# A change to a kernel

A Trainium2 kernel in raw Bass. Each change is traced through the code before it is run; then its result is given, and at the end why.

## The inputs

From the reference program:

~~~python
D_MODEL = 1024
BATCH = 1
SEQ = 512
DEPTH = 2
D_MIX = D_MODEL
POOL_WINDOWS = (2, 4, 8, 16)
POOL_GROUPS = len(POOL_WINDOWS)
POOL_WIDTH = D_MIX // 4
POOL_CH = POOL_WIDTH // POOL_GROUPS
SG_HEADS = 4
SG_WIDTH = D_MIX // 4
SG_DIM = SG_WIDTH // SG_HEADS
SG_CHUNK = 128
MLA_HEADS = 8
MLA_WIDTH = D_MIX - POOL_WIDTH - SG_WIDTH
V_DIM = MLA_WIDTH // MLA_HEADS
QK_NOPE = 64
QK_ROPE = 32
Q_LORA = D_MODEL // 4
KV_LORA = D_MODEL // 8
ROPE_THETA = 10000.0
Q_BLOCK = 128
ATTN_SCALE = (QK_NOPE + QK_ROPE) ** -0.5
IN_SPLITS = (POOL_WIDTH,
             POOL_WIDTH + SG_WIDTH,
             POOL_WIDTH + 2 * SG_WIDTH,
             POOL_WIDTH + 2 * SG_WIDTH + Q_LORA,
             POOL_WIDTH + 2 * SG_WIDTH + Q_LORA + KV_LORA)
N_IN = POOL_WIDTH + 2 * SG_WIDTH + Q_LORA + KV_LORA + QK_ROPE
N_EXPERTS = 64
TOP_K = 8
N_EXPERT_GROUPS = 8
TOPK_GROUPS = 4
EXPERT_FF = D_MODEL // 4
SHARED_FF = EXPERT_FF
ROUTED_SCALE = 2.5
EXPERT_BLOCK = 128
EPS = 1e-6
~~~

The reference program's inputs, by name, type and shape:

~~~text
x: float32 [1, 512, 1024]
c: float32 [1, 1024]
positions: int32 [1, 512]
w_ada: float32 [2, 1024, 6144]
b_ada: float32 [2, 6144]
w_in: float32 [2, 1024, 1184]
w_pool: float32 [2, 4, 64, 64]
pool_scale: float32 [2, 256]
w_spatial: float32 [2, 4, 128, 128]
b_spatial: float32 [2, 4, 128]
g_q: float32 [2, 256]
w_uq: float32 [2, 256, 768]
g_kv: float32 [2, 128]
w_ukv: float32 [2, 128, 1024]
w_out: float32 [2, 1024, 1024]
w_router: float32 [2, 1024, 64]
router_bias: float32 [2, 64]
w_gate: float32 [2, 64, 1024, 256]
w_up: float32 [2, 64, 1024, 256]
w_down: float32 [2, 64, 256, 1024]
ws_gate: float32 [2, 1024, 256]
ws_up: float32 [2, 1024, 256]
ws_down: float32 [2, 256, 1024]
final_gain: float32 [1024]
~~~

## The kernel

This version passes the check below. Parts that the changes do not touch are left out, as marked.

~~~python
from contextlib import ExitStack
import numpy as np
import concourse.bass as bass
from concourse import mybir
ALU = mybir.AluOpType
ACT = mybir.ActivationFunctionType
AX = mybir.AxisListType.X
F32 = mybir.dt.float32
F32R = mybir.dt.float32r
BF16 = mybir.dt.bfloat16
I32 = mybir.dt.int32
U32 = mybir.dt.uint32
P = 128
D = 1024
DC = D // P
T = 512
TJ = T // P
# ... lines 18 to 27 left out
E, TOPK, NG, PER_G, TOPG = 64, 8, 8, 8, 4
FF = 256
# ... lines 30 to 44 left out
def lay_constants():
# ... lines 46 to 55 left out
    put("ident", np.eye(P))
# ... lines 57 to 61 left out
    for g, w in enumerate(WINDOWS):
# ... lines 63 to 106 left out
def trunk(nc, ins, out, scratch):
# ... lines 108 to 110 left out
    with stack:
# ... lines 112 to 115 left out
        def sem(name):
            return stack.enter_context(nc.semaphore(name))
# ... lines 118 to 125 left out
        ident, ones = cst("ident"), cst("ones")
# ... lines 127 to 131 left out
        hT, hT_r = sb_both(stack, "hT", [P, DC, T])
# ... lines 133 to 138 left out
        bank = [stack.enter_context(nc.psum_tensor(f"bank{i}", [P, 512], F32)) for i in range(8)]
# ... lines 140 to 164 left out
        with start_block as block:
            @block.sync
            def _(sp):
                sp.dma_start(hT[:, 0, :].bitcast(I32), positions.to_broadcast([P, T])).then_inc(s_start, 16)
# ... lines 169 to 177 left out
            def _(dve):
# ... lines 179 to 184 left out
                link(dve.tensor_copy(identb[:], ident))
                link(dve.tensor_copy(causalb[:], cst("causal")))
                ang, turns, red = hT[:, 1, :], hT[:, 2, :], hT[:, 3, :]
                link(dve.tensor_copy(red, hT[:, 0, :].bitcast(I32)))
# ... lines 189 to 252 left out
def mixer(nc, ins, l, v):
    const, cst, x, mod, cos, sin, h, hT, mixT, stat, bank, dram = (
        v[k] for k in "const cst x mod cos sin h hT mixT stat bank dram".split())
    ident, ones, identb, causalb = v["ident"], v["ones"], v["identb"], v["causalb"]
# ... lines 257 to 259 left out
    with ExitStack() as stack:
        def sb(name, shape, dt=F32):
            return stack.enter_context(nc.sbuf_tensor(name, shape, dt))
# ... lines 263 to 293 left out
        v_att = hT[:, 0:4, :].rearrange("p j (h d) -> p j h d", h=HEADS)
        probs = h[:].rearrange("p a (b n) -> p (a b) n", b=2)
        probsT = hT[:, 4:8, :]
# ... lines 297 to 331 left out
        with nc.Block() as block:
            @block.sync
            def _(sp):
# ... lines 335 to 343 left out
                for g, cols in enumerate((slice(COL_CQ, NIN), slice(0, COL_CQ))):
# ... lines 345 to 368 left out
            def _(pool):
# ... lines 370 to 375 left out
                for n, c in enumerate(CHUNKS):
# ... lines 377 to 391 left out
            def _(act):
# ... lines 393 to 428 left out
                for j in range(TJ):
                    act.wait_ge(s_vatt, j + 1)
                    act.activation(hT[:, j, :], bank[4 + j % 2][:], ACT.Copy).then_inc(s_vatte, 1)
# ... lines 432 to 497 left out
            def _(dve):
# ... lines 499 to 527 left out
                def turned_lo(j):
                    dve.wait_ge(s_hT_hi, j + 1)
                    for b in range(2):
                        i = dve.tensor_tensor(hT_r[:, 4 * b:4 * b + 4, j * P:j * P + P], bank[2 * j + b][:].rearrange("p (c t) -> p c t", c=4),
                                              hT_hi[b][:, :, j * P:j * P + P].bitcast(F32), ALU.subtract)
                    i.then_inc(s_hT, 1)
                for j in range(TJ):
                    normed(j)
                for j in range(TJ):
                    turned_lo(j)
                for n, c in enumerate(CHUNKS):
# ... lines 539 to 632 left out
            def _(pe):
# ... lines 634 to 637 left out
                for j in range(TJ):
                    pe.wait_ge(s_h, j + 1)
                    for c in range(DC):
                        i = pe.transpose(bank[2 * j + c // 4][:, (c % 4) * P:(c % 4) * P + P], h[:, j % 2, c:D:DC], ident)
                    i.then_inc(s_hTps, 1)
                def product(to, left, right, passes=((0, 0), (1, 0), (0, 1))):
                    for n, c in enumerate(CHUNKS):
# ... lines 645 to 666 left out
                for b, col in enumerate((COL_CQ, COL_CQ + P, COL_CKV)):
# ... lines 668 to 670 left out
                for b, col in enumerate((COL_CQ, COL_CQ + P, COL_CKV)):
# ... lines 672 to 687 left out
                for hd in range(SGH):
                    i = pe.transpose(bank[7][:, hd * P:hd * P + P], w_sp[:, hd, :], ident)
# ... lines 690 to 719 left out
                for m in range(2):
                    pe.wait_ge(s_biased, m + 1)
                    for j in range(TJ):
                        i = pe.transpose(bank[m][:, j * P:j * P + P], gated[:, j, 2 * m:2 * m + 2, :].rearrange("p h d -> p (h d)"), ident)
# ... lines 724 to 748 left out
                def turn(n):
# ... lines 750 to 752 left out
                    for k in range(i + 1):
                        ins_ = pe.transpose(bank[5][:, k * P:k * P + P], probs[:, n % 4, k * P:k * P + P], ident)
# ... lines 755 to 798 left out
def experts(nc, ins, l, v):
    cst, x, mod, h, hT, mixT, stat, bank, dram = (v[k] for k in "cst x mod h hT mixT stat bank dram".split())
    ident, ones, cum_pairs = v["ident"], v["ones"], v["cum_pairs"]
    h2_dram, y_dram, gathered_dma, scattered_dma = v["h2_dram"], v["y_dram"], v["gathered_dma"], v["scattered_dma"]
    SHIFT2, SCALE2, GATE2 = 3, 4, 5
    with ExitStack() as stack:
        def sb(name, shape, dt=F32):
            return stack.enter_context(nc.sbuf_tensor(name, shape, dt))
# ... lines 807 to 810 left out
        raw_gu = [sb(f"raw_gu{i}", [P, 2, DC, FF]) for i in range(2)]
        raw_d = [sb(f"raw_d{i}", [P, 2, D]) for i in range(2)] + [x[:, 0:2, :]]
        pair_gu = [hT[:].rearrange("p a n -> p (a n)").rearrange("p (k c f) -> p k c f", k=2, c=DC),
# ... lines 814 to 824 left out
        with ExitStack() as early:
            def sbe(name, shape):
                return early.enter_context(nc.sbuf_tensor(name, shape, F32))
            ws_g, ws_u, ws_d = sbe("ws_g", [P, DC, FF]), sbe("ws_u", [P, DC, FF]), sbe("ws_d", [P, 2, D])
# ... lines 829 to 835 left out
            act_sT, act_s, sil_s = sbe("act_sT", [P, 2, P]), sbe("act_s", [P, TJ, FF]), sbe("sil_s", [P, FF])
        both_hi = [v["sb_both"](stack, f"w_hi{n}", [P, 4, 2, FF]) for n in "ab"]
        hi_d, hi_d_r = v["sb_both"](stack, "w_hid", [P, 2, D])
        w_hi = [t for _, t in both_hi] + [hi_d_r]
        both_lo = [v["sb_both"](stack, f"w_lo{n}", [P, 4, 2, FF]) for n in "ab"]
# ... lines 841 to 849 left out
        act_b, sil_b = mod[:, SCALE2, 512:512 + FF], mod[:, SCALE2, 512 + FF:1024]
# ... lines 851 to 854 left out
        s_logit, s_score, s_M, s_MT, s_MTe, s_ranks, s_ranked = (sem(n) for n in "s_logit s_score s_M s_MT s_MTe s_ranks s_ranked".split())
        s_count, s_nb, s_cum, s_cume, s_tab, s_table = (sem(n) for n in "s_count s_nb s_cum s_cume s_tab s_table".split())
        s_sgu, s_ssil, s_sact, s_sT, s_sTe, s_sdown, s_sx = (sem(n) for n in "s_sgu s_ssil s_sact s_sT s_sTe s_sdown s_sx".split())
        y_part = [plain[:].rearrange("p c g f -> p (c g f)").rearrange("p (k n) -> p k n", k=2) for plain, _ in both_hi + both_lo]
        room = [raw_gu[0][:].rearrange("p g c f -> p (g c f)"), raw_gu[1][:].rearrange("p g c f -> p (g c f)"), hT[:].rearrange("p a n -> p (a n)")]
# ... lines 860 to 884 left out
        def begin():
            return group_steps(0, 0, 0, 0, 0, ((0, 0), (0, 1)))
# ... lines 887 to 905 left out
        def steps(eng, step):
            more, spare, group = spares(eng)
            def go(todo, then, prev, closed):
                known = todo + then + [None, None]
                for i, s in enumerate(todo):
                    step(s, known[i - 1] if i else prev, known[i + 1], known[i + 2], closed and i == len(todo) - 1)
            go(begin(), spare(0), None, True)
# ... lines 913 to 924 left out
        with nc.Block() as block:
            @block.sync
            def _(sp):
                sp.dma_start(w_router[:], dram("w_router", l).rearrange("o (p c) e -> p (o c) e", c=DC)).then_inc(s_w, 16)
                sp.dma_start(bias[:], dram("router_bias", l).to_broadcast([P, E])).then_inc(s_w, 16)
                sp.dma_start(ws_g[:], dram("ws_gate", l).rearrange("o (p c) f -> p (o c) f", c=DC)).then_inc(d_ws, 16)
                sp.dma_start(ws_u[:], dram("ws_up", l).rearrange("o (p c) f -> p (o c) f", c=DC)).then_inc(d_ws, 16)
                sp.dma_start(ws_d[:], dram("ws_down", l).rearrange("o (p c) n -> p (o c) n", c=2)).then_inc(d_ws, 16)
                def leading(s, k):
                    at = (bass.ds(l, 1), slice(s.side, s.side + 1))
                    if k == 0:
                        for i, w in enumerate((wg, wu)):
# ... lines 937 to 939 left out
                one, two, both = begin()
# ... lines 941 to 947 left out
                def load_one(s, k, sooner=0):
                    at = (bass.ds(l, 1), bass.ds(expert_of(sp, s.col), 1))
                    if k == 0:
                        wait(sp, lo[1], s.order - 1)
                        for i, w in enumerate((wg, wu)):
                            sp.dma_start(raw_gu[s.side][:, i], w[at].rearrange("a b (p c) f -> p (a b c) f", c=DC)).then_inc(raw_gu_in[s.side], 16)
                    else:
                        wait(sp, lo[2], s.order - sooner)
                        if s.down_at == 1:
                            sp.wait_ge(s_down, begin()[2].n + 1)
# ... lines 958 to 960 left out
                def load_two(s, last, i, k):
                    at = (bass.ds(l, 1), bass.ds(expert_of(sp, s.col + i), 1))
                    if k == 0:
                        if last is None and i == 0:
                            sp.wait_ge(s_sgu, TJ)
# ... lines 966 to 969 left out
                        for j, w in enumerate((wg, wu)):
# ... lines 971 to 1039 left out
            def _(pool):
# ... lines 1041 to 1070 left out
                    pool.wait_ge(s_sidx, s.n + 1)
                    pool.wait_ge(s_yout, s.n + 1)
                    pool.nop().then_inc(s_started, 1)
                    by_rows(s, lambda rows: pool.indirect_dma_start(
                        out=y_dram, in_=yb[s.par][0:rows], in_offset=None,
                        out_offset=bass.IndirectOffsetOnAxis(ap=sidx[s.par][0:rows, 0:1].bitcast(U32), axis=0),
                        bounds_check=bound_y, oob_is_err=False).then_inc(scattered_dma[s.par], 16))
                def scattered(half, par):
                    pool.wait_ge(scattered_dma[par], (before + half) * 16)
                    pool.nop().then_inc(s_scattered, 1)
                gather(begin()[0])
                gather(begin()[1])
                gathered(begin()[0])
                def step(s, prev, next_, after, closed):
                    if next_ is not None:
                        gathered(next_)
                    if after is not None:
                        gather(after)
                    if isinstance(s.n, int) and s.n < 2:
                        pool.nop().then_inc(s_scattered, 1)
                    else:
                        scattered(s.half, s.par)
                    if prev is not None:
                        scatter(prev)
                    if closed:
                        scatter(s)
                end = steps(pool, step)
                scattered(end, 0)
                scattered(end, 1)
                pool.reg_add(cum_pairs, cum_pairs, pool.to_reg(end))
            @block.scalar
            def _(act):
                for j in range(TJ):
                    act.wait_ge(s_hTps, j + 1)
                    for b in range(2):
                        i = act.activation(hT[:, 4 * b:4 * b + 4, j * P:j * P + P],
                                           bank[2 * (j % 2) + b][:].rearrange("p (c t) -> p c t", c=4), ACT.Copy)
# ... lines 1108 to 1117 stand in the diff
                    act.activation(act_sT[:], bank[5][:, 0:2 * P].rearrange("p (c t) -> p c t", c=2), ACT.Copy).then_inc(s_sTe, 1)
                def part_hi(k, s):
                    if k < 2:
                        act.wait_ge(raw_gu_in[s.side], (s.order - s.side) * 16 + 32)
                        act.activation(w_hi[k][:].rearrange("p c g f -> p g c f"), raw_gu[s.side][:, :, 4 * k:4 * k + 4, :], ACT.Copy).then_inc(hi[k], 1)
                    else:
                        act.wait_ge(raw_d_in[s.down_at], s.down_load * 16 + 16)
                        act.activation(w_hi[2][:], raw_d[s.down_at][:], ACT.Copy).then_inc(hi[2], 1)
                def turned(s):
                    act.wait_ge(s_turn, s.n + 1)
                    wait(act, s_gu, s.n)
                    for b in range(2):
                        i = act.activation((hbT_hi if s.kind == "one" else hbT)[:, 4 * b:4 * b + 4, :],
                                           bank_t[b][:].rearrange("p (c t) -> p c t", c=4), ACT.Copy)
                    i.then_inc(s_hb_hi, 1)
                def y_out(s):
                    act.wait_ge(s_down, s.n + 1)
                    act.wait_ge(s_scattered, s.n + 1)
# ... lines 1136 to 1148 stand in the diff
                    if alone:
                        part_hi(2, s)
                    if split:
                        if s.kind == "one":
                            act.wait_ge(s_gu_half, s.order + 1)
                            part_hi(0, next_)
                    if s.kind == "one" and prev is None and not closed:
                        act.wait_ge(s_gu_half, s.order + 1)
                        part_hi(2, s)
                    act.wait_ge(s_gu, s.n + 1)
                    wait(act, s_act, s.n)
                    act.activation(sil_b, bank_g[s.par][:, 0:FF], ACT.Silu).then_inc(s_sil, 1)
                    if split and s.kind == "one":
                        part_hi(1, next_)
                    if split and s.kind == "two":
                        part_hi(0, next_)
                    if next_ is not None and not alone:
                        turned(next_)
                    if split and s.kind == "two":
                        part_hi(1, next_)
                    if prev is not None:
                        y_out(prev)
                    for one in downs(s, prev, next_, closed):
                        part_hi(2, one)
                    act.wait_ge(s_actT, s.n + 1)
                    act.activation((actT_hi if s.kind == "one" else actT)[:], bank_a[:, 0:2 * P].rearrange("p (c t) -> p c t", c=2), ACT.Copy).then_inc(s_aT_hi, 1)
                    if alone:
                        turned(next_)
                    if closed:
                        y_out(s)
                steps(act, step)
                with act.If(l < DEPTH - 1):
                    v["first_out"](act, s_first).then_inc(s_moved, 1)
                    act.wait_ge(s_moved, 1)
                for j in range(TJ):
                    act.wait_ge(s_xout, j + 1)
# ... lines 1185 to 1188 left out
            def _(dve):
# ... lines 1190 to 1198 left out
                def shared_act(j):
                    dve.wait_ge(s_ssil, j + 1)
                    dve.tensor_tensor(act_s[:, j, :], bank[j % 2][:, FF:2 * FF], sil_s[:], ALU.mult).then_inc(s_sact, 1)
                def shared_sum(j):
                    for b in range(2):
                        dve.wait_ge(s_sdown, 2 * j + b + 1)
                        link(dve.tensor_tensor(shared_y[:, b, :], bank_s[b][:], mod[:, GATE2, 512 * b:512 * b + 512], ALU.mult))
                        dve.tensor_tensor(x[:, j, 512 * b:512 * b + 512], x[:, j, 512 * b:512 * b + 512], shared_y[:, b, :], ALU.add).then_inc(s_sx, 1)
                score, sel_score, junk, chosen, weight, left = (rt[:, k] for k in range(6))
# ... lines 1208 to 1210 left out
                dve.wait_ge(s_score, 1)
                dve.wait_ge(s_w, 32)
                link(dve.tensor_tensor(sel_score, score, bias[:].unsqueeze(1).to_broadcast([P, TJ, E]), ALU.add))
                for j in range(TJ):
                    for g in range(NG):
                        i = dve.max(top[:, j * NG + g, :], sel_score[:, j, g * PER_G:g * PER_G + PER_G])
                link(i)
                group = small[:, 0:TJ * NG].rearrange("p (j g) -> p j g", j=TJ)
                link(dve.tensor_tensor(small[:, 0:TJ * NG], top[:, :, 0], top[:, :, 1], ALU.add))
                better, ties = junk, left
                this = group.unsqueeze(3).to_broadcast(grouped)
                for j in range(TJ):
                    this, other = group[:, j, :].unsqueeze(2).to_broadcast([P, NG, NG]), group[:, j, :].unsqueeze(1).to_broadcast([P, NG, NG])
                    dve.tensor_tensor(by_group(better)[:, j], other, this, ALU.is_gt)
                    i = dve.tensor_tensor(by_group(ties)[:, j], other, this, ALU.is_equal)
                link(i)
                link(dve.tensor_tensor(ties, ties, cst("lower_group").unsqueeze(1).to_broadcast([P, TJ, E]), ALU.mult))
                link(dve.tensor_tensor(better, better, ties, ALU.add))
                keep = small[:, 32:64].rearrange("p (j g) -> p j g", j=TJ)
                link(dve.tensor_reduce(small[:, 32:64], better.rearrange("p j (g e) -> p (j g) e", g=NG), AX, ALU.add))
                link(dve.tensor_scalar(small[:, 32:64], small[:, 32:64], float(TOPG), None, ALU.is_lt))
                link(dve.tensor_scalar(small[:, 0:32], small[:, 32:64], -MASKED, MASKED, ALU.mult, ALU.add))
                def spread(a):
                    return a.rearrange("p (q o) -> p q o", o=1).to_broadcast([P, TJ * NG, PER_G])
                flat = [a.rearrange("p j (g e) -> p (j g) e", g=NG) for a in (sel_score, left)]
                link(dve.tensor_tensor(flat[0], flat[0], spread(small[:, 32:64]), ALU.mult))
                link(dve.tensor_tensor(flat[0], flat[0], spread(small[:, 0:32]), ALU.add))
                for j in range(TJ):
                    link(dve.max(top[:, j, :], sel_score[:, j, :]))
                    i = dve.match_replace(out=left[:, j, :], in_to_replace=top[:, j, :], in_values=sel_score[:, j, :], imm_value=TAKEN)
                link(i)
                dve.tensor_scalar(chosen, left, (TAKEN + MASKED) / 2, None, ALU.is_lt).then_inc(s_M, 1)
                dve.wait_ge(s_M, 1)
                link(dve.tensor_tensor(weight, score, chosen, ALU.mult))
                link(dve.tensor_reduce(small[:, 0:TJ], weight, AX, ALU.add))
                link(dve.reciprocal(small[:, 4:8], small[:, 0:TJ]))
# ... lines 1247 to 1253 stand in the diff
                dve.tensor_scalar(key, n_, float(E), cst("tie", E), ALU.mult, ALU.add)
                link(dve.scalar_tensor_tensor(out=cnt[0:E, 1, 0:E], in0=bank[5][0:E, 320:320 + E], scalar=float(E), in1=cst("ties", E), op0=ALU.mult, op1=ALU.add))
                link(dve.tensor_scalar(cnt[0:E, 2, 0:E], cnt[0:E, 1, 0:E], key, None, ALU.is_gt))
                link(dve.tensor_reduce(pos, cnt[0:E, 2, 0:E], AX, ALU.add))
                link(dve.tensor_scalar(wide, pos, float(E // 2), float(LANE), ALU.is_lt, ALU.mult))
                link(dve.scalar_tensor_tensor(out=over, in0=n_, scalar=-float(LANE), in1=wide, op0=ALU.add, op1=ALU.subtract))
                link(dve.tensor_scalar(small[0:E, 8:12], cst("steps", E), over, None, ALU.is_lt))
                dve.tensor_reduce(small[0:E, 12:13], small[0:E, 8:12], AX, ALU.add).then_inc(s_nb, 1)
                dve.tensor_scalar(cnt[0:E, 1, 0:NTAB], cst("place", E), pos, None, ALU.is_equal)
                dve.wait_ge(s_nb, 1)
                dve.wait_ge(s_MT, 1)
                dve.tensor_copy(chosenT[0:E], bank[7][0:E, :].rearrange("p (j t) -> p j t", j=TJ)).then_inc(s_MTe, 1)
                dve.wait_ge(s_cum, 1)
                link(dve.tensor_copy(small[0:E, 13:14], bank[5][0:E, 257:258]))
                link(dve.tensor_tensor(small[0:E, 15:16], small[0:E, 13:14], small[0:E, 12:13], ALU.subtract))
                dve.tensor_scalar(cnt[0:E, 2, 0:2 * MORE], cst("spare", E), small[0:E, 15:16], None, ALU.is_ge)
                dve.tensor_scalar(cnt[0:E, 2, 2 * MORE:4 * MORE], cst("spare", E), small[0:E, 13:14], None, ALU.is_ge)
                link(dve.scalar_tensor_tensor(out=small[0:E, 20:21], in0=small[0:E, 15:16], scalar=-float(P), in1=wide, op0=ALU.mult, op1=ALU.add))
                dve.tensor_scalar(cnt[0:E, 0, :], ones[0:E, :], small[0:E, 20:21], LANE - NOWHERE, ALU.mult, ALU.add)
                dve.tensor_tensor(cnt[0:E, 1, 4:FIRST], cnt[0:E, 2, 0:2 * MORE], cnt[0:E, 2, 2 * MORE:4 * MORE], ALU.subtract).then_inc(s_cume, 1)
                dve.wait_ge(s_ranks, 1)
                for j in range(TJ):
                    link(dve.tensor_tensor(junk[:, j, :], bank[6][:, j * E:j * E + E], chosen[:, j, :], ALU.mult))
                link(dve.tensor_scalar(left, chosen, -NO_SLOT, NO_SLOT, ALU.mult, ALU.add))
                link(dve.tensor_tensor(rank[:].rearrange("p e j -> p j e"), junk, left, ALU.add))
                dve.wait_ge(s_tab, 1)
                dve.tensor_copy(block_expert[:], bank[7][0:1, 0:NTAB])
                dve.memset(rank_off[:, FIRST:NTAB], 0.0)
                link(dve.tensor_tensor(rank_off[:, 4:FIRST], cst("spare_rank"), bank[7][:, 2 * P:2 * P + 2 * MORE], ALU.add))
                link(dve.tensor_tensor(cnt[0:1, 2, 0:NTAB], bank[7][0:1, P:P + NTAB], cst("lane_rows", 1), ALU.add))
                link(dve.tensor_tensor(cnt[0:1, 2, 4:FIRST], cnt[0:1, 2, 4:FIRST], rank_off[0:1, 4:FIRST], ALU.subtract))
                dve.tensor_scalar(block_rows[:], cnt[0:1, 2, 0:NTAB], 0.0, float(T), ALU.max, ALU.min)
                link(dve.tensor_copy(small[0:1, 21:22], bank[7][0:1, 3 * P:3 * P + 1]))
                link(dve.tensor_scalar(cnt[0:1, 0, 0:MORE], cst("even", 1), small[0:1, 21:22], None, ALU.is_lt))
                link(dve.tensor_reduce(small[0:1, 22:23], cnt[0:1, 0, 0:MORE], AX, ALU.add))
                dve.tensor_copy(more_pairs[:, 0:1], small[0:1, 22:23])
                link(dve.tensor_scalar(more_pairs[:, 1:2], small[0:1, 22:23], -2.0, float(FIRST), ALU.mult, ALU.add))
                dve.wait_ge(s_ranks, 2)
                for j in range(TJ):
                    dve.tensor_scalar(meta[:, j, :, 1], bank[4][:, j * E:j * E + E], float(T), cst("token")[:, j:j + 1], ALU.mult, ALU.add)
                    i = dve.tensor_scalar(meta[:, j, :, 0], chosen[:, j, :], 0.0, cst("token")[:, j:j + 1], ALU.mult, ALU.add)
                i.then_inc(s_table, 1)
                def select(s):
                    of = [expert_of(dve, s.col + k) for k in range(1 if s.kind == "one" else 2)]
                    wait(dve, s_list, s.n)
                    def match(e, at, by):
                        to, n = sel[:, :, at], at.stop - at.start
                        slots = cst("slots")[:, 0:n].unsqueeze(1).to_broadcast([P, TJ, n])
                        ranks = rank[:, bass.ds(e, 1), :].rearrange("p e j -> p (e j)").unsqueeze(2).to_broadcast([P, TJ, n])
                        if by is None:
                            return dve.tensor_tensor(to, slots, ranks, ALU.is_equal)
                        return dve.scalar_tensor_tensor(out=to, in0=slots, scalar=by, in1=ranks, op0=ALU.add, op1=ALU.is_equal)
                    if s.kind == "one":
                        match(of[0], slice(0, P), rank_off[:, bass.ds(s.col, 1)] if s.spare else None).then_inc(s_sel, 1)
                    else:
                        match(of[0], slice(0, LANE), None)
                        match(of[1], slice(LANE, P), None).then_inc(s_sel, 1)
                def listing(s):
                    dve.wait_ge(s_list, s.n + 1)
                    wait(dve, s_gathered, s.n - 1)
                    for at, k in ((slice(0, P), 0),) if s.kind == "one" else ((slice(0, LANE), 0), (slice(LANE, P), 3)):
                        dve.tensor_copy(listed[at, bass.ds(s.col, 1), :].rearrange("p b k -> p (b k)"), bank_l[at, k:k + 3])
                        i = dve.tensor_scalar(gidx[s.par][at], bank_l[at, k:k + 1], NO_SLOT, None, ALU.add)
                    i.then_inc(s_gidx, 1)
                def part_lo(k, s):
                    dve.wait_ge(hi[k], s.order + 1)
                    if k < 2:
                        dve.tensor_tensor(w_lo[k][:].rearrange("p c g f -> p g c f"), raw_gu[s.side][:, :, 4 * k:4 * k + 4, :],
                                          w_hi[k][:].bitcast(F32).rearrange("p c g f -> p g c f"), ALU.subtract).then_inc(lo[k], 1)
                    else:
                        dve.tensor_tensor(w_lo[2][:], raw_d[s.down_at][:], w_hi[2][:].bitcast(F32), ALU.subtract).then_inc(lo[2], 1)
                def turned_lo(s):
                    dve.wait_ge(s_hb_hi, s.n + 1)
                    for b in range(2):
                        i = dve.tensor_tensor(hbT_lo[:, 4 * b:4 * b + 4, :], bank_t[b][:].rearrange("p (c t) -> p c t", c=4),
# ... lines 1329 to 1345 stand in the diff
                    if after is not None:
                        select(after)
                    if alone:
                        part_lo(2, s)
                    if split and s.kind == "one":
                        part_lo(0, next_)
                    if s.kind == "one" and prev is None and not closed:
                        part_lo(2, s)
                    if after is not None:
                        listing(after)
                    dve.wait_ge(s_sil, s.n + 1)
                    wait(dve, s_actT, s.n)
                    dve.wait_ge(s_gidx, s.n + 1)
                    dve.scalar_tensor_tensor(out=act_b, in0=bank_g[s.par][:, FF:2 * FF], scalar=listed[:, bass.ds(s.col, 1), 2],
                                             in1=sil_b, op0=ALU.mult, op1=ALU.mult).then_inc(s_act, 1)
                    def act_lo():
                        dve.wait_ge(s_aT_hi, s.n + 1)
                        dve.tensor_tensor(actT_lo[:], bank_a[:, 0:2 * P].rearrange("p (c t) -> p c t", c=2), actT_hi[:].bitcast(F32), ALU.subtract).then_inc(s_aT_lo, 1)
                    if alone:
                        act_lo()
                    if split:
                        if s.kind == "two":
                            part_lo(0, next_)
                        turned_lo(next_)
                        part_lo(1, next_)
                    for one in downs(s, prev, next_, closed):
                        part_lo(2, one)
                    if s.kind == "one" and not alone:
                        act_lo()
                    dve.wait_ge(s_scattered, s.n + 1)
                    dve.tensor_scalar(sidx[s.par][:], listed[:, bass.ds(s.col, 1), 1], NO_SLOT, None, ALU.add).then_inc(s_sidx, 1)
                steps(dve, step)
                dve.wait_ge(d_x_back, 16)
                for j in range(TJ):
                    for k in range(4):
                        part = y_part[k]
                        dve.wait_ge(y_in[k], 16 * (j + 1))
                        if k == 0:
                            dve.tensor_tensor(yb[0], part[:, 0], part[:, 1], ALU.add).then_inc(s_ysum, 1)
                        else:
                            link(dve.tensor_tensor(yb[0], yb[0], part[:, 0], ALU.add))
                            dve.tensor_tensor(yb[0], yb[0], part[:, 1], ALU.add).then_inc(s_ysum, 1)
                        dve.wait_ge(s_ysum, 4 * j + k + 1)
                    link(dve.tensor_tensor(yb[0], yb[0], mod[:, GATE2, :], ALU.mult))
                    dve.tensor_tensor(x[:, j, :], x[:, j, :], yb[0], ALU.add).then_inc(s_xout, 1)
                    dve.wait_ge(s_xout, j + 1)
            @block.tensor
            def _(pe):
                def turn_tokens(j):
                    pe.wait_ge(s_h, j + 1)
                    wait(pe, s_hT, j - 1)
                    for c in range(DC):
                        i = pe.transpose(bank[2 * (j % 2) + c // 4][:, (c % 4) * P:(c % 4) * P + P], h2[j][:, c:D:DC], ident)
                    i.then_inc(s_hTps, 1)
                def logits(j):
                    pe.wait_ge(s_hT, j + 1)
                    for c in range(DC):
                        i = pe.matmul(bank[4][:, j * E:j * E + E], hT[:, c, j * P:j * P + P], w_router[:, c, :], start=c == 0, stop=c == DC - 1)
                    return i
                turn_tokens(0)
                pe.wait_ge(s_w, 32)
                for j in range(1, TJ):
# ... lines 1408 to 1419 stand in the diff
                    for c in range(2):
                        i = pe.transpose(bank[5][:, c * P:c * P + P], act_s[:, j, c:FF:2], ident)
                    i.then_inc(s_sT, 1)
                    pe.wait_ge(s_sTe, j + 1)
                    for b in range(2):
                        wait(pe, s_sx, 2 * (j - 1) + b + 1)
                        for c in range(2):
                            i = pe.matmul(bank_s[b][:], act_sT[:, c, :], ws_d[:, c, 512 * b:512 * b + 512], start=c == 0, stop=c == 1)
# ... lines 1428 to 1434 stand in the diff
                    pe.matmul(bank[5][0:E, 256:257], chosen[:, j, :], ones[:, 0:1], start=j == 0, stop=j == TJ - 1)
# ... lines 1436 to 1451 stand in the diff
                    i = pe.matmul(bank[4][:, j * E:j * E + E], chosenT[0:E, j, :], cst("before", E)[:, 0:E], start=True, stop=True)
                i.then_inc(s_ranks, 1)
                pe.wait_ge(s_cume, 1)
                pe.matmul(bank[7][0:1, 0:NTAB], cst("which", E), cnt[0:E, 1, 0:NTAB], start=True, stop=True)
# ... lines 1456 to 1462 stand in the diff
                    wait(pe, s_gidx, s.n)
                    for k, e in enumerate(experts_):
                        for j in range(TJ):
                            i = pe.matmul(bank_l[:, 3 * k:3 * k + 3], sel[:, j, :], meta[:, j, bass.ds(e, 1), :].rearrange("p e k -> p (e k)"), start=j == 0, stop=j == TJ - 1)
                    i.then_inc(s_list, 1)
                def turn(s):
                    pe.wait_ge(s_gathered, s.n + 1)
                    for c in range(DC):
                        i = pe.transpose(bank_t[c // 4][:, (c % 4) * P:(c % 4) * P + P], hb[s.par][:, c:D:DC], ident)
                    i.then_inc(s_turn, 1)
                def product(dst, a_hi, a_lo, b_hi, b_lo, first, last):
                    pe.matmul(dst, a_hi, b_hi, start=first, stop=False)
                    pe.matmul(dst, a_hi, b_lo, start=False, stop=False)
                    return pe.matmul(dst, a_lo, b_hi, start=False, stop=last)
                lanes = slice(0, LANE), slice(LANE, P)
                def gate_up(s):
                    wait(pe, s_act, s.n - 1)
                    if s.kind == "one":
                        pe.wait_ge(s_hb_lo, s.order + 1)
                        for k in range(2):
                            pe.wait_ge(lo[k], s.order + 1)
                            for c in range(4):
                                cc = 4 * k + c
                                i = product(bank_g[s.par][:], hbT_hi[:, cc, :], hbT_lo[:, cc, :],
                                            w_hi[k][:, c].rearrange("p g f -> p (g f)"), w_lo[k][:, c].rearrange("p g f -> p (g f)"), cc == 0, cc == DC - 1)
                            i.then_inc((s_gu_half, s_gu)[k], 1)
                    else:
                        pe.wait_ge(s_hb_hi, s.n + 1)
                        for k in range(2):
                            pe.wait_ge(pair_gu_in[k], s.order * 32 + 32)
                        for c in range(DC):
                            for k, lane in enumerate(lanes):
                                i = pe.matmul(bank_g[s.par][lane, :], hbT[:, c, lane], pair_gu[k][:, :, c, :], start=c == 0, stop=c == DC - 1)
                        i.then_inc(s_gu, 1)
                def down(s):
                    wait(pe, s_yout, s.n)
                    if s.kind == "one":
                        pe.wait_ge(s_aT_lo, s.order + 1)
                        pe.wait_ge(lo[2], s.order + 1)
                        for c in range(2):
                            for b in range(2):
                                w = slice(512 * b, 512 * b + 512)
                                i = product(bank_y[b][:], actT_hi[:, c, :], actT_lo[:, c, :], w_hi[2][:, c, w], w_lo[2][:, c, w], c == 0, c == 1)
                    else:
                        pe.wait_ge(s_aT_hi, s.n + 1)
                        for k in range(2):
                            pe.wait_ge(pair_d_in[k], s.order * 16 + 16)
                        for b in range(2):
                            for c in range(2):
                                for k, lane in enumerate(lanes):
                                    i = pe.matmul(bank_y[b][lane, :], actT[:, c, lane], pair_d[k][:, c, 512 * b:512 * b + 512], start=c == 0, stop=c == 1)
                    i.then_inc(s_down, 1)
                def turn_act(s):
                    pe.wait_ge(s_act, s.n + 1)
                    pe.wait_ge(s_sx, 2 * TJ)
                    for c in range(2):
                        i = pe.transpose(bank_a[:, c * P:c * P + P], act_b[:, c:FF:2], ident)
# ... lines 1520 to 1531 stand in the diff
                        list_block(after)
                    if next_ is not None:
                        turn(next_)
                    if prev is not None:
                        down(prev)
                    turn_act(s)
                    if closed:
                        down(s)
                steps(pe, step)
                with pe.If(l < DEPTH - 1):
                    pe.wait_ge(d_coming_row, 16)
                    v["first_pieces"](pe, coming, coming_row, d_coming, s_first)
        clear(nc, sems)
_NAMES = ["x", "c", "positions", "w_ada", "b_ada", "w_in", "w_pool", "pool_scale", "w_spatial", "b_spatial", "g_q", "w_uq",
          "g_kv", "w_ukv", "w_out", "w_router", "router_bias", "w_gate", "w_up", "w_down", "ws_gate", "ws_up", "ws_down",
          "final_gain"]
def kernel(**inputs):
    import concourse.bacc as bacc
    from concourse.bass_utils import run_bass_kernel_spmd
    arrays = {n: np.ascontiguousarray(inputs[n]) for n in _NAMES}
    arrays["const"] = lay_constants()
    nc = bacc.Bacc("TRN2", target_bir_lowering=False, num_devices=1)
    ins = {n: nc.dram_tensor(f"in_{n}", a.shape, mybir.dt.from_np(a.dtype), kind="ExternalInput").ap() for n, a in arrays.items()}
    out = nc.dram_tensor("out_0", (1, T, D), F32, kind="ExternalOutput").ap()
    h2_rows = nc.dram_tensor("h2_rows", (T, D), F32, kind="Internal").ap()
    y_rows = nc.dram_tensor("y_rows", (TOPK * T, D), F32, kind="Internal").ap()
    x_rows = nc.dram_tensor("x_rows", (2 * P, D), F32, kind="Internal").ap()
    trunk(nc, ins, out, (h2_rows, y_rows, x_rows))
    r = run_bass_kernel_spmd(nc, [{f"in_{n}": a for n, a in arrays.items()}], core_ids=[0])
    return r.results[0]["out_0"]
~~~

## The check

Each version is built for the chip and then run in the instruction-level simulator with its race detector on. The run must end, and the outputs must be finite and agree with the reference within bounds. A version can fail by a data race, a semaphore race, a deadlock, NaN or inf, wrong values, a read of memory that it has not written, or a refusal by the build. The simulator fills memory that was never written with NaN and refuses most reads of bytes that still belong to an earlier tile.

## Change 1, to the kernel above

~~~diff
--- before.py
+++ after.py
@@ -1108,10 +1108,12 @@
                     i.then_inc(s_hT, 1)
                 act.wait_ge(s_logit, 1)
                 act.activation(rt[:, 0], bank[4][:, 0:TJ * E].rearrange("p (j e) -> p j e", j=TJ), ACT.Sigmoid).then_inc(s_score, 1)
-                for j in range(TJ):
+                def shared_silu(j):
                     act.wait_ge(s_sgu, j + 1)
                     wait(act, s_sact, j)
                     act.activation(sil_s[:], bank[j % 2][:, 0:FF], ACT.Silu).then_inc(s_ssil, 1)
+                shared_silu(0)
+                shared_silu(1)
                 def shared_turned(j):
                     act.wait_ge(s_sT, j + 1)
                     wait(act, s_sdown, 2 * j)
@@ -1136,13 +1138,14 @@
                     for b in range(2):
                         i = act.activation(yb[s.par][:, 512 * b:512 * b + 512], bank_y[b][:], ACT.Copy)
                     i.then_inc(s_yout, 1)
+                shared_silu(2)
+                shared_silu(3)
+                part_hi(0, begin()[0])
+                turned(begin()[0])
                 shared_turned(0)
-                shared_turned(1)
-                part_hi(0, begin()[0])
                 part_hi(1, begin()[0])
-                turned(begin()[0])
-                shared_turned(2)
-                shared_turned(3)
+                for j in range(1, TJ):
+                    shared_turned(j)
                 def step(s, prev, next_, after, closed):
                     split = next_ is not None and next_.kind == "one"
                     alone = s.kind == "one" and closed
@@ -1247,7 +1250,6 @@
                 link(dve.tensor_scalar(small[:, 4:8], small[:, 4:8], 2.5, None, ALU.mult))
                 dve.tensor_tensor(meta[:, :, :, 2], weight, small[:, 4:8].unsqueeze(2).to_broadcast([P, TJ, E]), ALU.mult)
                 shared_act(0)
-                shared_act(1)
                 dve.wait_ge(s_count, 1)
                 n_, key, pos, wide, over = (small[0:E, i:i + 1] for i in (14, 16, 17, 18, 19))
                 link(dve.tensor_copy(n_, bank[5][0:E, 256:257]))
@@ -1329,17 +1331,19 @@
                                               hbT_hi[:, 4 * b:4 * b + 4, :].bitcast(F32), ALU.subtract)
                     i.then_inc(s_hb_lo, 1)
                 dve.wait_ge(s_h2, 16 * TJ)
-                for n in range(2):
-                    select(begin()[n])
-                    shared_act(2 + n)
-                    listing(begin()[n])
+                select(begin()[0])
+                shared_act(1)
+                listing(begin()[0])
+                select(begin()[1])
+                listing(begin()[1])
+                shared_act(2)
+                shared_act(3)
+                part_lo(0, begin()[0])
+                turned_lo(begin()[0])
                 shared_sum(0)
-                part_lo(0, begin()[0])
-                shared_sum(1)
                 part_lo(1, begin()[0])
-                turned_lo(begin()[0])
-                shared_sum(2)
-                shared_sum(3)
+                for j in range(1, TJ):
+                    shared_sum(j)
                 def step(s, prev, next_, after, closed):
                     split = next_ is not None and next_.kind == "one"
                     alone = s.kind == "one" and closed
@@ -1408,12 +1412,14 @@
                     turn_tokens(j)
                     logits(j - 1)
                 logits(TJ - 1).then_inc(s_logit, 1)
+                def shared_half(j, k):
+                    for c in range(DC):
+                        i = pe.matmul(bank[j % 2][:, k * FF:k * FF + FF], hT[:, c, j * P:j * P + P], (ws_g, ws_u)[k][:, c, :], start=c == 0, stop=c == DC - 1)
+                    return i
                 def shared(j):
                     wait(pe, s_sact, j - 1)
-                    for k, w in enumerate((ws_g, ws_u)):
-                        for c in range(DC):
-                            i = pe.matmul(bank[j % 2][:, k * FF:k * FF + FF], hT[:, c, j * P:j * P + P], w[:, c, :], start=c == 0, stop=c == DC - 1)
-                    i.then_inc(s_sgu, 1)
+                    shared_half(j, 0)
+                    shared_half(j, 1).then_inc(s_sgu, 1)
                 def shared_down(j):
                     pe.wait_ge(s_sact, j + 1)
                     wait(pe, s_sTe, j)
@@ -1428,7 +1434,7 @@
                         i.then_inc(s_sdown, 1)
                 pe.wait_ge(d_ws, 48)
                 shared(0)
-                shared(1)
+                shared_half(1, 0)
                 chosen = rt[:, 3]
                 pe.wait_ge(s_M, 1)
                 for j in range(TJ):
@@ -1436,16 +1442,15 @@
                 for j in range(TJ):
                     i = pe.matmul(bank[5][0:E, 320:320 + E], ones[:, 0:E], chosen[:, j, :], start=j == 0, stop=j == TJ - 1)
                 i.then_inc(s_count, 1)
+                for j in range(TJ):
+                    i = pe.transpose(bank[7][0:E, j * P:j * P + P], chosen[:, j, :], ident)
+                i.then_inc(s_MT, 1)
                 for j in range(TJ):
                     for k in range(j + 1):
                         i = pe.matmul(bank[6][:, j * E:j * E + E], cst("before") if k == j else ones, chosen[:, k, :], start=k == 0, stop=k == j)
                 i.then_inc(s_ranks, 1)
-                for j in range(TJ):
-                    i = pe.transpose(bank[7][0:E, j * P:j * P + P], chosen[:, j, :], ident)
-                i.then_inc(s_MT, 1)
                 pe.wait_ge(s_nb, 1)
                 pe.matmul(bank[5][0:E, 257:258], cst("upto", E)[:, 0:E], small[0:E, 12:13], start=True, stop=True).then_inc(s_cum, 1)
-                shared(2)
                 pe.wait_ge(s_MTe, 1)
                 pe.wait_ge(s_score, 1)
                 for j in range(TJ):
@@ -1456,7 +1461,7 @@
                 pe.matmul(bank[7][0:1, P:P + NTAB], small[0:E, 14:15], cnt[0:E, 1, 0:NTAB], start=True, stop=True)
                 pe.matmul(bank[7][:, 2 * P:2 * P + 2 * MORE], cnt[0:E, 0, :], cnt[0:E, 1, 4:FIRST], start=True, stop=True)
                 pe.matmul(bank[7][0:1, 3 * P:3 * P + 1], small[0:E, 12:13], ones[0:E, 0:1], start=True, stop=True).then_inc(s_tab, 1)
-                shared(3)
+                shared_half(1, 1).then_inc(s_sgu, 1)
                 def list_block(s):
                     experts_ = [expert_of(pe, s.col + k) for k in range(1 if s.kind == "one" else 2)]
                     pe.wait_ge(s_sel, s.n + 1)
@@ -1520,12 +1525,12 @@
                     i.then_inc(s_actT, 1)
                 pe.wait_ge(s_table, 1)
                 list_block(begin()[0])
-                shared_down(0)
                 list_block(begin()[1])
-                shared_down(1)
+                shared(2)
+                shared(3)
                 turn(begin()[0])
-                shared_down(2)
-                shared_down(3)
+                for j in range(TJ):
+                    shared_down(j)
                 def step(s, prev, next_, after, closed):
                     gate_up(s)
                     if after is not None:
~~~

### Trace

1. Hunks in order.
- ACT: the silu loop becomes `shared_silu`, called for 0 and 1. It touches banks 0/1, `sil_s`, s_sgu, s_sact, s_ssil.
- ACT prologue: silu 2 and 3, `part_hi(0)`, `turned`, turned 0, `part_hi(1)`, turned 1 to 3.
- DVE: `shared_act(1)` leaves the spot before `s_count`.
- DVE prologue: select 0, act 1, listing 0, select 1, listing 1, act 2, act 3, `part_lo(0)`, `turned_lo`, sum 0, `part_lo(1)`, sums 1 to 3.
- PE: `shared_half(j, k)` splits gate from up, and for j=1 only the gate half stays early.
- PE: the bank 7 transposes (s_MT) go ahead of the bank 6 ranks. `shared(2)` leaves, and `shared_half(1, 1)` replaces `shared(3)`.
- PE tail: list 0, list 1, shared 2, shared 3, turn 0, downs 0 to 3.

2. Split of j=1. `shared_half(1, 0)` writes bank[1] columns 0:256 over c=0..7, start at 0 and stop at 7. `shared_half(1, 1)` writes columns 256:512. Does the second start damage the gate half? The Trainium skill (PSUM) says that `first_mm` clears bits over the bank and not data, and the gate group has already stopped. Between the halves PE writes only banks 5, 7, 6 and 4. ACT reads bank 1 after `s_sgu` reaches 2, incremented by the second half alone. Bank 1 keeps both halves.

3. Reuse of banks 0 and 1. Their last token-transpose readers finished before `logits(3)`, which waits `s_hT` 4. `shared(2)` waits `s_sact` 1, so DVE has read bank 0; DVE had waited `s_ssil` 1, so ACT had read it as well. `shared(3)` waits `s_sact` 2 and covers bank 1 likewise. `sil_s` is rewritten only after `wait(act, s_sact, j)`: 0, 1, 2, 3. Closed on all four trips.

4. Routing chain. PE: `s_M` 1, `s_count`, `s_MT`, `s_ranks` 1, wait `s_nb` 1, `s_cum`, wait `s_MTe`, `s_ranks` 2, wait `s_cume`, `s_tab`. DVE: `shared_act(0)` needs `s_ssil` 1, hence `s_sgu` 1, which PE gave before waiting for `s_M`. DVE then takes count, nb, MT, MTe, cum, cume, ranks 1, tab, ranks 2, table. The transposes moved forward read `chosen` after `s_M`. Bank 7 is overwritten by the `which` product only after `s_cume`, later in DVE order than the `chosenT` copy. Each wait has an earlier producer.

5. Could `shared_act(1)` hang? It comes after `select(0)` (`s_sel` 1) and waits `s_ssil` 2. ACT needs `s_sgu` 2 and `s_sact` 1. PE issues `shared_half(1, 1)` before `pe.wait_ge(s_table, 1)`, with no wait on this DVE operation. Then `s_sact` is 2, and `listing(0)` waits `s_list` 1, given by list 0 after `s_sel` 1. `select(1)` gives `s_sel` 2; list 1 waits `s_gidx` 1; `listing(1)` gives `s_gidx` 2. Shared 2 and 3 give `s_sgu` 3 and 4, then `s_sact` 3 and 4. No cycle.

6. Turn and downs. `turn(begin()[0])` waits `s_gathered` 1. Pool gathers blocks 0 and 1 from the listings, both before shared 2 in DVE order, so Pool depends on no down. ACT silu 3 waits `s_sgu` 4, then `part_hi(0)` waits the load count 32, then `turned` waits `s_turn` 1, which precedes the downs on PE. DVE waits `hi[0]` 1 and `s_hb_hi` 1, both given before `shared_turned(0)`. Down 0 needs `s_sTe` 1, then sum 0 gives `s_sx` 1 and 2. `part_lo(1)` waits `hi[1]` 1, given after turned 0. Down 1 waits `s_sx` 1 and 2; down 3 waits 5 and 6. The last sum makes 8 for `turn_act`. The order runs to the end.

7. Bank aliases are set in omitted lines. Could `bank_l` be bank 0 or 1, now listed before shared 2 and 3? The earlier version listed block 0 after shared 3 while silu 3 on bank 1 and act 2 on bank 0 were still unordered with it, and it passes; so `bank_l` is neither. `bank_t` was written between down 1 and down 2, so it differs from bank 5 and from `bank_s`; it was also unordered with act 3 on bank 1. The s_table wait covers readers of banks 4, 6 and 7 by DVE. A lone placement of one `bank_t` on bank 0 is not excluded by print, but nothing printed points to it.

8. Memory after `early` closes. `w_hi*`, `w_hid` and `w_lo*` are allocated later and may take the space of `ws_g`, `ws_u`, `ws_d` (8192 bytes each) and what follows. Does the earlier `part_hi(0)` overwrite `ws_g` still in use? Silu 3 waited `s_sgu` 4, so all gate/up products are complete; MATMULs complete in order by the Trainium skill (TensorE). `part_hi(1)` is later still. `w_hid` over `ws_d` is written after `s_gu_half` 1, and `gate_up` follows down 3 on PE.

9. `part_lo(0)`, `turned` and `turned_lo` now no longer wait for down 0, which reads `act_s[:, 0]`. Can their targets overlap `act_s[:, 0:2]` (2048 bytes), formerly dead by then? The targets are 8192 and 4096 bytes wide. `act_sT` precedes `act_s` and `act_s[:, 2:4]` follows. If those three lie contiguously, a target that wide touching the first two slices also touches a neighbour that the passing version still used after these writes. Routing buffers are finished by `s_table`, ahead of `s_turn` and `s_sgu` 4.

10. Earlier gathers. Blocks 0 and 1 may now land in `hb` before shared 2 and 3 read `hT`, `ws_g`, `ws_u`. `hb` is defined in an omitted line. `hT` is wholly `pair_gu[0]`, whose first load waits `s_sgu` TJ, which argues against `hb` being inside it. The `ws_*` bytes are first in line for `both_hi`. `s_h2` 16*TJ is still waited before `select(0)`, ahead of either gather.

11. Names. `shared_silu`, `part_hi`, `turned` and `begin` are defined before use; `shared_half` returns its last matmul for `.then_inc`. Operands keep their shapes and engines, no tensor is added, and each semaphore keeps its total: s_sgu 4, s_ssil 4, s_sact 4, s_sTe 4.

12. Forecast: the riskiest new access is `part_hi(0)` writing possible `ws_g` bytes before any down; silu 3's wait on `s_sgu` 4 closes it. Remaining doubt is in the omitted aliases of `hb`, `hbT_*` and `bank_t`. The printed lines show no fault, and a pass is expected.

Verdict before the run: it passes the check (chance of passing: 86 in 100).

### Result

The version passed the check. It also gave the right result on a Trainium2 chip.

## Why change 1 passed

A near version read memory that it had not written, or went out of bounds:

~~~text
RuntimeError: Attempt to read data for sbuf tensor ws_g (id: 64) accessed memory that's potentially conflicting with
  - w_hia_r (line 113, 
~~~

From that version to this one:

~~~diff
--- before.py
+++ after.py
@@ -1139,10 +1139,11 @@
                         i = act.activation(yb[s.par][:, 512 * b:512 * b + 512], bank_y[b][:], ACT.Copy)
                     i.then_inc(s_yout, 1)
+                shared_silu(2)
+                shared_silu(3)
                 part_hi(0, begin()[0])
-                shared_silu(2)
+                turned(begin()[0])
+                shared_turned(0)
                 part_hi(1, begin()[0])
-                shared_silu(3)
-                turned(begin()[0])
-                for j in range(TJ):
+                for j in range(1, TJ):
                     shared_turned(j)
                 def step(s, prev, next_, after, closed):
@@ -1336,10 +1337,11 @@
                 select(begin()[1])
                 listing(begin()[1])
+                shared_act(2)
+                shared_act(3)
                 part_lo(0, begin()[0])
-                shared_act(2)
+                turned_lo(begin()[0])
+                shared_sum(0)
                 part_lo(1, begin()[0])
-                shared_act(3)
-                turned_lo(begin()[0])
-                for j in range(TJ):
+                for j in range(1, TJ):
                     shared_sum(j)
                 def step(s, prev, next_, after, closed):
~~~

The easiest place to break is ACT's first write into `w_hi[0]`. `ws_g` is an `early` tensor, and `both_hi` is allocated after that stack has closed. The near version's message shows that `w_hia_r` shares bytes with `ws_g`.

`part_hi(0, begin()[0])` waits only for its load, `raw_gu_in` at 32. It does not wait for PE. Here it follows `shared_silu(3)` on ACT, whose `act.wait_ge(s_sgu, j + 1)` needs 4. The fourth increment ends `shared(3)`, so every gate and up product has finished reading `ws_g` and `ws_u`. The version before the change had all four silus ahead of this write too.

The near version put `part_hi(0)` ahead of `shared_silu(2)`. Only `s_sgu` 2 and `s_sact` 1 then stood before the write, while `shared(2)` and `shared(3)` still had to read `ws_g`. The refused read is likely one of their gate products; the cut message does not name the instruction. The overlap comes from the message, and the ordering from the code.

The gate half of bank 1 survives the later start because `first_mm` clears bits, not data, and that group was complete. The PSUM page of the Trainium skill states this.

The trace in hindsight. The forecast was right. Step 8 decided it and step 12 named it: `part_hi(0)` over `ws_g`, closed by `s_sgu` 4.

Step 7 is false at "it was also unordered with act 3 on bank 1". Before the change, `shared_down(1)` waited `s_sx` 1. That came from `shared_sum(0)`, after `shared_act(3)` on DVE, so the later turn was ordered behind act 3. Print therefore left bank 1 as open for `bank_t` as bank 0.

Steps 7, 9 and 10 rested partly on left-out placements; step 8's overlap was a guess that the near message confirms for `ws_g`. The pass settles for this program the doubts on `bank_t`, `hb` and `hbT_*` in the simulator, and the chip's result was right as well.

To carry over. When prologue work is reordered around a buffer allocated after an earlier stack has closed, find the wait before its first write that counts the last read of the old tensor. A wait for the new data's load does not cover that read if the load was issued without waiting for it.
